# A change to a kernel

A Trainium2 kernel in raw Bass. Each change is traced through the code before it is run; then its result is given, and at the end why.

## The inputs

From the reference program:

~~~python
D_MODEL = 1024
BATCH = 1
SEQ = 128
DEPTH = 1
DEC_BATCH = 1
DEC_SEQ = 512
PAST_LEN = 128
GRID_W = 64
HEAD_DIM = 64
NA_HEADS = D_MODEL // (2 * HEAD_DIM)
DIFF_HEADS = D_MODEL // (4 * HEAD_DIM)
NA_WIDTH = NA_HEADS * HEAD_DIM
DIFF_WIDTH = DIFF_HEADS * 2 * HEAD_DIM
MIX_WIDTH = NA_WIDTH + DIFF_WIDTH
QKV_WIDTH = 3 * NA_WIDTH + 3 * DIFF_WIDTH
NA_WIN_H = 8
NA_WIN_W = 16
N_EXPERTS = 16
EC_CAPACITY_FACTOR = 2
D_FF = int(math.ceil(8 * D_MODEL / 3 / 128)) * 128
ROPE_THETA = 10000.0
Q_BLOCK = 128
NORM_EPS = 1e-5
NEG_INF = -1e30
DEEPNORM_ALPHA = (2.0 * DEPTH) ** 0.25
DEEPNORM_BETA = (8.0 * DEPTH) ** -0.25
kernel_name = "hybrid_na_diffattn_ec_moe_dit_step"
~~~

The reference program's inputs, by name, type and shape:

~~~text
x_prompt: float32 [1, 128, 1024]
x_sample: float32 [1, 512, 1024]
cache_na_k: float32 [1, 1, 8, 128, 64]
cache_na_v: float32 [1, 1, 8, 128, 64]
cache_diff_k: float32 [1, 1, 4, 2, 128, 64]
cache_diff_v: float32 [1, 1, 4, 128, 128]
c: float32 [1, 1024]
c_ctx: float32 [1024]
w_ada: float32 [1, 1024, 6144]
b_ada: float32 [1, 6144]
w_in: float32 [1, 1024, 3072]
w_out: float32 [1, 1024, 1024]
na_rel_bias: float32 [1, 8, 15, 31]
lambda_q1: float32 [1, 64]
lambda_k1: float32 [1, 64]
lambda_q2: float32 [1, 64]
lambda_k2: float32 [1, 64]
subln_g: float32 [1, 128]
ln1_g: float32 [1, 1024]
ln1_b: float32 [1, 1024]
ln2_g: float32 [1, 1024]
ln2_b: float32 [1, 1024]
w_router: float32 [1, 1024, 16]
w_gate: float32 [1, 16, 1024, 2816]
w_up: float32 [1, 16, 1024, 2816]
w_down: float32 [1, 16, 2816, 1024]
~~~

## The kernel

This version passes the check below. Parts that the changes do not touch are left out, as marked.

~~~python
import math
from contextlib import ExitStack
import numpy as np
import concourse.bass as bass
from concourse import mybir
from concourse.alu_op_type import AluOpType as ALU
F32 = mybir.dt.float32
F32R = mybir.dt.float32r
U32 = mybir.dt.uint32
ACT = mybir.ActivationFunctionType
AX_X = mybir.AxisListType.X
P = 128
D = 1024
KT = D // P
HALF_K = KT // 2
CTX = 128
LAT = 512
TOK = CTX + LAT
TT = TOK // P
# ... lines 20 to 27 left out
NAK = NEAR + CTX
# ... lines 29 to 32 left out
E = 16
CAP_L = 2 * LAT // E
CAP_C = 2 * CTX // E
CAP = CAP_L + CAP_C
STREAM = 96
# ... lines 38 to 41 left out
FPC = 2
NC_F = FT // FPC
# ... lines 44 to 47 left out
PIECES = 3 * NC_F
EXPERT_CHUNKS = E * PIECES
ALPHA = 2.0 ** 0.25
EPS = 1e-5
LAMBDA_INIT = 0.8 - 0.6 * math.exp(-0.3 * 0)
# ... lines 53 to 56 left out
        self.sem, self.k = sem, 0
def build(nc, a):
    ctx = ExitStack()
    with ctx:
        def sem(name):
            return ctx.enter_context(nc.semaphore(name))
        ring = ctx.enter_context(nc.sbuf_tensor("ring", [P, RING, CW], F32))
        ps = ctx.enter_context(nc.psum_tensor("ps", [P, 8, 512], F32))
        mod_rows = nc.dram_tensor("mod_rows", [6, 2, D], F32, kind="Internal").ap()
        x1_rows = nc.dram_tensor("x1_rows", [TOK, D], F32, kind="Internal").ap()
        acc_rows = nc.dram_tensor("acc_rows", [TOK, D], F32, kind="Internal").ap()
        places = [ctx]
        count = [0]
        def take(n, dtype=F32):
            count[0] += 1
            return places[-1].enter_context(nc.sbuf_tensor(f"place{count[0]}", [P, n], dtype))[:, :]
# ... lines 73 to 78 stand in the diff
        modT = take(6 * KT * 2).rearrange("p (m k v) -> p m k v", m=6, k=KT)
        wroute = take(KT * E).rearrange("p (k e) -> p k e", k=KT)
        subg = take(P)
        lam_s = take(8)
        silu_c = take(2 * KT).rearrange("p (k v) -> p k v", k=KT)
        badaT = take(6 * KT).rearrange("p (m k) -> p m k", m=6)
        UNITS = TT * GROUPS
        stat = take(UNITS * 4).rearrange("p (u c) -> p u c", c=4)
        total = take(UNITS * 4).rearrange("p (u c) -> p u c", c=4)
# ... lines 88 to 90 left out
        qna, qdf = (take(GROUPS * TOK).rearrange("p (i t) -> p i t", i=GROUPS) for _ in range(2))
        kna, kdf = (take(GROUPS * (TOK + CTX)).rearrange("p (i t) -> p i t", i=GROUPS) for _ in range(2))
        V = take((TT + 1) * GROUPS * 256).rearrange("p (t i n) -> p t i n", t=TT + 1, i=GROUPS)
        places.append(ctx.enter_context(ExitStack()))
        xH, xL = (take(KT * TOK, F32R).rearrange("p (k t) -> p k t", k=KT) for _ in range(2))
        wHi = take(2 * CW, F32R).rearrange("p (b n) -> p b n", b=2)
        wLo = take(CW, F32R)
        h32 = take(2 * TOK).rearrange("p (b t) -> p b t", b=2)
        silu_rows = take(2 * D).rearrange("p (v d) -> p v d", v=2)
# ... lines 100 to 113 left out
        dve_own = Tally(sem("dve_own"))
# ... lines 115 to 129 left out
        def multiplied(c):
            i, s = c // 3, c % 3
            return (qk_ready, 4 * i + 2 * s + 2) if s < 2 else (v_ready, TT * (i + 1))
        def issue(eng, n):
            if n >= RING:
                eng.wait_ge(*released(n - RING))
            kind, c = stream[n]
            size = 2 * TOK if kind == "x" else CW
            eng.dma_start(ring[:, n % RING, 0:size], SOURCES[kind][c]).then_inc(landed[n % RING], 16)
        def slot(kind, c):
            return place_of[kind, c] % RING
        def arrived(eng, kind, c):
            n = place_of[kind, c]
            eng.wait_ge(landed[n % RING], 16 * (n // RING + 1))
        def chain(ins):
# ... lines 145 to 158 stand in the diff
        lam_tmp = kout[:, 1, 0:2 * HD].rearrange("p (m d) -> p m d", m=2)
        c_landed = sem("c_landed")
        crow_landed = sem("crow_landed")
        const_landed = sem("const_landed")
        cache_landed = sem("cache_landed")
        wide_zero = sem("wide_zero")
        silu_done = sem("silu_done")
        silu_spread = sem("silu_spread")
        ada_added = sem("ada_added")
# ... lines 168 to 182 left out
        CONSTS = [(ident, "ident"), (rotM, "rotM"), (cosT, "cosT"), (sinT, "sinT"), (wroute, "w_router")]
        n_const = len(CONSTS) + 2
        HALVES = ((0, TOK // 2), (TOK // 2, TOK))
        with nc.Block() as block:
            @block.sync
            def _(eng):
# ... lines 189 to 192 left out
                eng.dma_start(silu_rows, a["crows"].partition_broadcast(P)).then_inc(crow_landed, 16)
                eng.dma_start(lam_in, a["lambdas"].partition_broadcast(P)).then_inc(crow_landed, 16)
# ... lines 195 to 198 left out
                eng.dma_start(subg, a["subln_g"].partition_broadcast(P)).then_inc(const_landed, 16)
                n = EARLY + KT // 2
                for i in range(GROUPS):
# ... lines 202 to 204 left out
                    if i == 0:
                        for j in range(GROUPS):
                            eng.dma_start(kna[:, j, TOK:], a["cacheKT"][j, 0]).then_inc(cache_landed, 16)
                            eng.dma_start(kdf[:, j, TOK:], a["cacheKT"][j, 1]).then_inc(cache_landed, 16)
                            eng.dma_start(V[:, TT, j, :], a["cacheV"][j]).then_inc(cache_landed, 16)
# ... lines 210 to 212 left out
            def _(eng):
                for i in range(GROUPS):
                    eng.wait_ge(v_copied, i * TT + 1)
# ... lines 216 to 222 left out
            def _(eng):
                eng.wait_ge(silu_done, 1)
                for n in range(EARLY):
# ... lines 226 to 229 left out
                    for j in range(2):
                        for k in range(KT):
                            mm = eng.matmul(ps[:, 4 + n % 4, j * STREAM:(j + 1) * STREAM], w[:, k, j * P:(j + 1) * P],
                                            silu_w[:, k, :], start=(k == 0), stop=(k == KT - 1))
                    mm.then_inc(ada_used, 1)
                def halves(c):
                    return (x.rearrange("p (k n) -> p k n", k=KT) for x in (wHi[:, c % 2, :], wLo))
                def project(i, g):
                    c, n = 3 * i + g // 2, 4 * i + g
                    wh, wl = halves(c)
                    cols = slice((g % 2) * P, (g % 2 + 1) * P)
                    outs = [ps[:, 2 * (n % 2) + b, 0:TOK // 2] for b in range(2)]
# ... lines 242 to 244 left out
                    for k in range(KT):
                        if n == 0:
                            eng.wait_ge(x_split, k + 1)
                        for out, (t0, t1) in zip(outs, HALVES):
                            eng.matmul(out, wh[:, k, cols], xH[:, k, t0:t1], start=(k == 0), stop=False)
                            eng.matmul(out, wh[:, k, cols], xL[:, k, t0:t1], start=False, stop=False)
                    eng.wait_ge(wlo_done, c + 1)
                    for k in range(KT):
                        for out, (t0, t1) in zip(outs, HALVES):
                            mm = eng.matmul(out, wl[:, k, cols], xH[:, k, t0:t1], start=False, stop=(k == KT - 1))
                    mm.then_inc(qk_ready, 1)
                def values(i, t):
                    c, n = 3 * i + 2, i * TT + t
                    wh, wl = halves(c)
                    out, own = ps[:, 4 + n % 2, 0:256], slice(t * P, (t + 1) * P)
# ... lines 260 to 268 left out
                    for k in range(KT):
                        mm = eng.matmul(out, xH[:, k, own], wl[:, k, :], start=False, stop=(k == KT - 1))
                    mm.then_inc(v_ready, 1)
                for i in range(GROUPS):
# ... lines 273 to 278 left out
                    for n, src in enumerate((qdf, kdf)):
# ... lines 280 to 283 left out
                        eng.matmul(ps[:, 6 + n, :], rotM, src[:, i, CTX:TOK], start=True, stop=True).then_inc(rot_ready, 1)
                    values(i, 3)
                    eng.wait_ge(rot_read, 2 * i + 1)
                    for n, src in enumerate((kna, kdf)):
                        mm = eng.transpose(ps[:, 6, n * P:(n + 1) * P], src[:, i, 0:CTX], ident)
                    mm.then_inc(kctx_ready, 1)
                    values(i, 4)
            @block.scalar
            def _(eng):
# ... lines 293 to 297 left out
                def raw(k):
                    return ring[:, slot("x", k // 2), (k % 2) * TOK:(k % 2 + 1) * TOK]
# ... lines 300 to 308 left out
                for k in range(0, KT, 2):
# ... lines 310 to 313 left out
                    for v, t0, t1 in ((0, 0, CTX), (1, CTX, TOK)):
                        eng.activation(h32[:, 0, t0:t1], raw(k)[:, t0:t1], ACT.Identity,
                                       bias=modT[:, 0, k, v:v + 1], scale=modT[:, 1, k, v:v + 1]).then_inc(h_made, 1)
# ... lines 317 to 320 left out
                def leave(i, g):
# ... lines 322 to 324 left out
                    for b, (t0, t1) in enumerate(HALVES):
                        ins = eng.activation(dst[:, i, t0:t1], ps[:, 2 * (n % 2) + b, 0:TOK // 2], ACT.Copy, scale=sc)
                    ins.then_inc(qk_copied, 1)
                def copy_values(i, t):
                    n = i * TT + t
# ... lines 330 to 352 left out
            def _(eng):
# ... lines 354 to 356 left out
                for n in range(EARLY):
                    eng.wait_ge(ada_used, n + 1)
                    src = ps[:, 4 + n % 4, 0:2 * STREAM].rearrange("p (j c) -> p j c", j=2)[:, :, 0:2]
                    eng.tensor_tensor(flat[:, 2 * n:2 * n + 2, :], src,
                                      b_flat[:, 2 * n:2 * n + 2].unsqueeze(2).broadcast_to([P, 2, 2]), ALU.add
                                      ).then_inc(ada_added, 1)
                eng.wait_ge(ada_added, EARLY)
                eng.tensor_scalar(modT[:, 1], modT[:, 1], 1.0, None, ALU.add).then_inc(mod_done, 1)
                eng.wait_ge(mod_done, 1)
                def raw(k):
                    return ring[:, slot("x", k // 2), (k % 2) * TOK:(k % 2 + 1) * TOK]
                def make(k):
# ... lines 369 to 372 left out
                    for v, t0, t1 in ((0, 0, CTX), (1, CTX, TOK)):
                        eng.tensor_scalar(h32[:, 1, t0:t1], raw(k)[:, t0:t1], modT[:, 1, k, v:v + 1],
                                          modT[:, 0, k, v:v + 1], ALU.mult, ALU.add).then_inc(h_made, 1)
                def make_low(k):
                    eng.wait_ge(th_done, k + 1)
                    eng.tensor_tensor(xL[:, k, :], h32[:, k % 2, :], xH[:, k, :].bitcast(F32), ALU.subtract
                                      ).then_inc(x_split, 1)
                def low(c):
# ... lines 381 to 383 left out
                    eng.tensor_tensor(wLo, ring[:, slot("in", c), :], wHi[:, c % 2, :].bitcast(F32), ALU.subtract
                                      ).then_inc(wlo_done, 1)
                def late(j):
                    arrived(eng, "late", j)
                    w = ring[:, slot("late", j), :].rearrange("p (j d) -> p j d", j=2)
                    for jj in range(2):
                        for v in range(2):
                            ins = eng.tensor_tensor_reduce(junk, w[:, jj, :], silu_rows[:, v, :], 1.0, 0.0, ALU.mult, ALU.add,
                                                           flat[:, 2 * (EARLY + j) + jj, v:v + 1])
                            if jj + v < 2:
                                chain(ins)
# ... lines 395 to 404 left out
                for m in range(2):
                    eng.tensor_tensor_reduce(lam_tmp[:, m, :], lam_in[:, 2 * m, :], lam_in[:, 2 * m + 1, :], 1.0, 0.0,
                                             ALU.mult, ALU.add, lam_s[:, m:m + 1]).then_inc(lam_ready, 1)
                eng.wait_ge(silu_spread, 1)
                for i in range(GROUPS):
# ... lines 410 to 417 left out
                    for n, x in enumerate((qdf, kdf)):
                        eng.wait_ge(rot_ready, 2 * i + n + 1)
                        lat = x[:, i, CTX:TOK]
                        tmp = rtmp[:, n, :]
                        eng.tensor_tensor(tmp, ps[:, 6 + n, :], sinT, ALU.mult).then_inc(rot_read, 1)
                        chain(eng.tensor_tensor(lat, lat, cosT, ALU.mult))
                        eng.wait_ge(rot_read, 2 * i + n + 1)
                        eng.tensor_tensor(lat, lat, tmp, ALU.add).then_inc(rope_done, 1)
# ... lines 426 to 428 left out
                chain(eng.tensor_tensor(rest, rest, b_flat[:, 2 * EARLY:].unsqueeze(2).broadcast_to([P, 6 * KT - 2 * EARLY, 2]),
                                        ALU.add))
                chain(eng.tensor_scalar(modT[:, 4], modT[:, 4], 1.0, None, ALU.add))
                eng.wait_ge(lam_exp, 1)
                chain(eng.tensor_tensor(lam_s[:, 4:5], lam_s[:, 3:4], lam_s[:, 2:3], ALU.subtract))
# ... lines 434 to 437 left out
        PT = take(11 * P).rearrange("p (c n) -> p c n", c=11)
# ... lines 439 to 441 left out
        lnG = take(D)
        lnB = take(D)
# ... lines 444 to 455 left out
        OT = take(D).rearrange("p (k t) -> p k t", k=KT)
# ... lines 457 to 498 left out
        O_BANK, WIDE_BANK = 6, 7
# ... lines 500 to 532 left out
        with nc.Block() as block:
            @block.sync
            def _(eng):
# ... lines 536 to 551 left out
                eng.dma_start(lnG, a["ln1_g"].partition_broadcast(P)).then_inc(ln_landed, 16)
                eng.dma_start(lnB, a["ln1_b"].partition_broadcast(P)).then_inc(ln_landed, 16)
# ... lines 554 to 556 left out
                eng.dma_start(G1, mod_rows[2, 1].partition_broadcast(P)).then_inc(g1_landed[0], 16)
                for k in range(STEPS):
# ... lines 559 to 562 left out
                    if at(k, 6) == TT - 2:
                        eng.wait_ge(wide_read, wide_no["h1", TT - 2] + 1)
                        eng.dma_start(G1, mod_rows[2, 0].partition_broadcast(P)).then_inc(g1_landed[1], 16)
# ... lines 566 to 569 left out
            def _(eng):
                def finish_tab(u):
# ... lines 572 to 574 left out
                    eng.tensor_tensor(tab, far[:, KINDS[t - 1]:KINDS[t - 1] + 1, :].broadcast_to([P, 2, NEAR]), tab,
                                      ALU.subtract).then_inc(tab_done, 1)
# ... lines 577 to 582 left out
                for k in range(STEPS):
# ... lines 584 to 586 left out
                    if s is not None:
# ... lines 588 to 590 left out
                        eng.tensor_tensor(x, x, lnG, ALU.mult).then_inc(x1_gained, 1)
                        eng.wait_ge(x1_gained, s + 1)
                        eng.tensor_tensor(x, x, lnB, ALU.add).then_inc(x1_done, 1)
# ... lines 594 to 596 left out
                    if s is not None:
# ... lines 598 to 600 left out
                        eng.tensor_scalar(x, x, ALPHA, None, ALU.mult).then_inc(x1_scaled, 1)
# ... lines 602 to 607 left out
            def _(eng):
                def scores(u):
# ... lines 610 to 621 left out
                    for m, h in enumerate(sides):
                        mm = eng.matmul(ps[:, 2 * m, NAK:NAK + CTX], qdf[h, i, own], kdf[h, i, keys], start=True, stop=True)
                    mm.then_inc(s_ready, 1)
                    if t:
                        for m, h in enumerate(sides):
                            mm = eng.matmul(ps[:, 2 * m + 1, :], qdf[h, i, own], kdf[h, i, CTX:TOK], start=True, stop=True)
                        mm.then_inc(s_ready, 1)
# ... lines 629 to 633 left out
                def turn_p(u, n):
# ... lines 635 to 641 left out
                    src = probs(u, part, t)
                    first = 0 if n < 3 else 3
                    for c in range(cs):
                        mm = eng.transpose(ps[:, bank, c * P:(c + 1) * P], src[:, (first + c) * P:(first + c + 1) * P], ident)
                    mm.then_inc(t_ready, 1)
                def turn_tile(name, s, half, src):
                    bank = turn_bank((name, s, half))
                    for c in range(4):
                        k = half * 4 + c
                        mm = eng.transpose(ps[:, bank, c * P:(c + 1) * P], src[:, k * P:(k + 1) * P], ident)
                    mm.then_inc(t_ready, 1)
# ... lines 653 to 672 left out
                def weigh_all(u):
# ... lines 674 to 676 left out
                    for c in range(cs):
                        v = V[:, (c if c else TT) if t else 0, i, P:2 * P]
                        mm = eng.matmul(ps[:, O_BANK, P:2 * P], PT[:, 6 + c, :], v, start=(c == 0), stop=(c == cs - 1))
                    mm.then_inc(o_ready, 1)
# ... lines 681 to 685 left out
                def project(s, half, ks):
# ... lines 687 to 689 left out
                    for j in ks:
# ... lines 691 to 694 left out
                        mm = eng.matmul(ps[:, WIDE_BANK, :], OT[:, j, :], w, start=(j == 0), stop=(j == KT - 1))
                        if s == TT - 1 and j % HALF_K == HALF_K - 1:
                            mm.then_inc(out_used, 1)
                    if s < TT - 1 and ks[-1] == KT - 1:
                        mm.then_inc(half_ready, 1)
                eng.wait_ge(cache_landed, 48 * GROUPS)
                eng.wait_ge(mod_copied, 1)
                eng.transpose(ps[0:12 * KT, WIDE_BANK, 0:P], mod_c, ident).then_inc(mod_turned, 1)
                for k in range(STEPS):
# ... lines 704 to 726 left out
                    if s is not None:
                        eng.wait_ge(aff_done, s + 1)
                        wide_bank(("a", s))
                        eng.transpose(ps[0:E, WIDE_BANK, 0:P], aff[:, ORDER[s], :], ident).then_inc(aff_turned, 1)
# ... lines 731 to 737 left out
                    if s is not None:
                        eng.wait_ge(t_copied, turn_no["x", s, 1] + 1)
                        wide_bank(("r", s))
                        for j in range(KT):
                            mm = eng.matmul(ps[:, WIDE_BANK, 0:E], h2T[:, j, :], wroute[:, j, :],
                                            start=(j == 0), stop=(j == KT - 1))
                        mm.then_inc(logit_ready, 1)
                eng.wait_ge(spot_done, 1)
                eng.transpose(ps[0:CAP, WIDE_BANK, 0:E], best[0:E], ident[0:E, 0:E])
                eng.transpose(ps[0:CAP, WIDE_BANK, E:2 * E], spotF[0:E], ident[0:E, 0:E]).then_inc(slots_turned, 1)
            @block.scalar
            def _(eng):
                def exp(u, part):
                    t, i = unit(u)
                    eng.wait_ge(max_done, 4 * u + (3 if part % 2 == 0 else 4))
                    eng.activation(probs(u, part, t), columns(part, t), ACT.Exp, bias=stat[:, u, part:part + 1],
                                   scale=-1.0 if part < 2 else 1.0, accum_out=total[:, u, part:part + 1]
# ... lines 755 to 764 left out
                for k in range(STEPS):
# ... lines 766 to 780 left out
                    if s is not None:
                        eng.wait_ge(rms_sq, s + 1)
                        eng.activation(rms[:, 1, 4 * s:4 * s + 4], rms[:, 0, 4 * s:4 * s + 4], ACT.Sqrt).then_inc(rms_rt, 1)
# ... lines 784 to 793 left out
                    if s is not None:
                        eng.wait_ge(var_ready, s + 1)
                        eng.activation(bnag[:, 2:3], bnag[:, 1:2], ACT.Sqrt).then_inc(std_ready, 1)
                    s = at(k, 7)
                    if s is not None:
# ... lines 799 to 801 left out
                        for half in range(2):
                            use = turn_no["x", s, half]
                            eng.wait_ge(t_ready, use + 1)
                            for c in range(4):
                                j = 4 * half + c
                                ins = eng.activation(h2T[:, j, :], ps[:, 4 + use % 2, c * P:(c + 1) * P], ACT.Identity,
                                                     bias=modT[:, 3, j, v:v + 1], scale=modT[:, 4, j, v:v + 1])
                            ins.then_inc(t_copied, 1)
                    s = at(k, 10)
                    if s is not None:
                        t = ORDER[s]
                        eng.wait_ge(wide_read, wide_no["r", s] + 1)
                        eng.activation(aff[:, t, :], aff[:, t, :], ACT.Exp, accum_out=asum[:, t:t + 1]).then_inc(aff_exp, 1)
            @block.vector
            def _(eng):
                def maxima(u):
# ... lines 818 to 820 left out
                    for m in range(2):
                        src, out = columns(m, t), stat[:, u, m:m + 1]
                        if t:
                            eng.wait_ge(tab_done, u + 1)
                            eng.tensor_tensor_reduce(src, src, tabs[:, u % 3, m, :], 1.0, 3e38, ALU.add, ALU.min,
                                                     out).then_inc(max_done, 1)
                        else:
                            eng.tensor_reduce(out, src, AX_X, ALU.min).then_inc(max_done, 1)
# ... lines 829 to 833 left out
                def combine(u):
                    t, i = unit(u)
                    eng.wait_ge(p_done, 4 * u + 4)
                    chain(eng.reciprocal(rec[:, u, :], total[:, u, :]))
                    chain(eng.tensor_scalar(rec[:, u, 3:4], rec[:, u, 3:4], total[:, u, 2:3], lam_s[:, 4:5], ALU.mult, ALU.mult))
                    eng.scalar_tensor_tensor(out=probs(u, 2, t), in0=probs(u, 3, t), scalar=rec[:, u, 3:4],
                                             in1=probs(u, 2, t), op0=ALU.mult, op1=ALU.add).then_inc(a_done, 1)
                def outputs(u):
# ... lines 842 to 846 left out
                    src = ps[:, O_BANK, :]
                    for m in range(2):
                        c0 = i * P + m * HD
                        eng.tensor_scalar(O[:, s % 2, c0:c0 + HD], src[:, m * HD:(m + 1) * HD], rec[:, u, m:m + 1], None,
                                          ALU.mult)
                    eng.tensor_scalar(O[:, s % 2, LAT + i * P:LAT + (i + 1) * P], src[:, P:2 * P], rec[:, u, 2:3], None,
                                      ALU.mult).then_inc(o_done, 1)
                def heads(s, h):
                    return O[:, s % 2, LAT + h * P:LAT + (h + 1) * P]
                def squares(s):
                    eng.wait_ge(o_done, GROUPS * (s + 1))
                    for h in range(GROUPS):
                        ins = eng.tensor_tensor_reduce(scr[:, 0:P], heads(s, h), heads(s, h), 1.0 / P, EPS, ALU.mult, ALU.add,
                                                       rms[:, 0, 4 * s + h:4 * s + h + 1])
                        if h < GROUPS - 1:
                            chain(ins)
                    ins.then_inc(rms_sq, 1)
                def scale_heads(s):
                    eng.wait_ge(rms_rt, s + 1)
                    chain(eng.reciprocal(rms[:, 2, 4 * s:4 * s + 4], rms[:, 1, 4 * s:4 * s + 4]))
                    for h in range(GROUPS):
                        ins = eng.scalar_tensor_tensor(out=heads(s, h), in0=heads(s, h),
                                                       scalar=rms[:, 2, 4 * s + h:4 * s + h + 1], in1=subg,
                                                       op0=ALU.mult, op1=ALU.mult)
                    ins.then_inc(o_scaled, 1)
                def gated(s, half):
                    cols = slice(half * 512, (half + 1) * 512)
                    x = x1[:, s % 3, cols]
                    eng.wait_ge(g1_landed[0], 16)
                    if s == TT - 1:
                        eng.wait_ge(g1_landed[1], 16)
                    if s < TT - 1:
# ... lines 879 to 881 left out
                    eng.tensor_tensor(scr, ps[:, WIDE_BANK, :], G1[:, cols], ALU.mult).then_inc(wide_read, 1)
                    eng.wait_ge(x_landed[s % 3], 16 * (s // 3 + 1))
                    eng.wait_ge(wide_read, wide_no[f"h{half}", s] + 1)
                    chain(eng.scalar_tensor_tensor(out=x, in0=x, scalar=ALPHA, in1=scr, op0=ALU.mult, op1=ALU.add))
                def moments(s):
                    x = x1[:, s % 3, :]
                    for c in range(2):
                        chain(eng.bn_stats(bnst[:, c, :], x[:, c * 512:(c + 1) * 512]))
                    chain(eng.bn_aggr(bnag[:, 0:2], bnst))
                    eng.tensor_scalar(bnag[:, 1:2], bnag[:, 1:2], EPS, None, ALU.add).then_inc(var_ready, 1)
                def normalise(s):
                    x = x1[:, s % 3, :]
                    eng.wait_ge(std_ready, s + 1)
                    chain(eng.reciprocal(bnag[:, 3:4], bnag[:, 2:3]))
                    eng.tensor_scalar(x, x, bnag[:, 0:1], bnag[:, 3:4], ALU.subtract, ALU.mult).then_inc(norm_done, 1)
                def shift_logits(s):
                    t = ORDER[s]
                    eng.wait_ge(logit_ready, s + 1)
                    logits = ps[:, WIDE_BANK, 0:E]
                    chain(eng.tensor_reduce(amax[:, t:t + 1], logits, AX_X, ALU.max))
                    eng.tensor_scalar(aff[:, t, :], logits, amax[:, t:t + 1], None, ALU.subtract).then_inc(wide_read, 1)
                def share(s):
                    t = ORDER[s]
                    eng.wait_ge(aff_exp, s + 1)
                    chain(eng.reciprocal(asum[:, t:t + 1], asum[:, t:t + 1]))
                    eng.tensor_scalar(aff[:, t, :], aff[:, t, :], asum[:, t:t + 1], None, ALU.mult).then_inc(aff_done, 1)
                def keep_shares(s):
                    t = ORDER[s]
                    eng.wait_ge(aff_turned, s + 1)
                    src = ps[0:E, WIDE_BANK, 0:P]
                    if t == 0:
                        ins = eng.tensor_copy(affT[0:E, 0:CTX], src)
                    else:
                        dst = affT[0:E, CTX:TOK].rearrange("p (r w) -> p r w", w=GRID)
                        ins = eng.tensor_copy(dst[:, :, (t - 1) * TILE_COLS:t * TILE_COLS],
                                              src.rearrange("p (w r) -> p r w", r=ROWS))
                    ins.then_inc(wide_read, 1)
                    eng.wait_ge(wide_read, wide_no["a", s] + 1)
                def pick(t0, t1, s0):
                    w = affT[0:E, t0:t1]
                    chain(eng.max(best[0:E, s0:s0 + 8], w))
                    chain(eng.max_index(spot[0:E, s0:s0 + 8], best[0:E, s0:s0 + 8], w))
                    chain(eng.match_replace(w, best[0:E, s0:s0 + 8], w, -1.0))
                eng.tensor_copy(mod_c.rearrange("p (m v k) -> p m v k", m=6, v=2), modT.rearrange("p m k v -> p m v k")
                                ).then_inc(mod_copied, 1)
                chain(eng.tensor_scalar(subg, subg, 1.0 - LAMBDA_INIT, None, ALU.mult))
                eng.wait_ge(mod_turned, 1)
                eng.tensor_copy(mod_r[0:12 * KT], ps[0:12 * KT, WIDE_BANK, 0:P]).then_inc(rows_copied, 1)
                picked = 0
                for k in range(STEPS):
# ... lines 932 to 952 left out
                        keep_shares(at(k, 11))
                    if any(at(k - r, 11) == TT - 2 for r in range(4)):
                        for r in range(picked, picked + 2):
                            pick(CTX, TOK, 8 * r)
                        picked += 2
                for r in range(picked, CAP_L // 8):
                    pick(CTX, TOK, 8 * r)
                for r in range(CAP_C // 8):
                    pick(0, CTX, CAP_L + 8 * r)
# ... lines 962 to 969 stand in the diff
        lnG = take(D)
        lnB = take(D)
        sc2_rows, sh2_rows, g2_rows = (take(D) for _ in range(3))
        wH, wL = (take(SPLITS * CW, F32R).rearrange("p (b n) -> p b n", b=SPLITS) for _ in range(2))
        xH, xL = (take(2 * KT * CAP, F32R).rearrange("p (e k s) -> p e k s", e=2, k=KT) for _ in range(2))
        hH, hL = (take(FT * CAP, F32R).rearrange("p (f s) -> p f s", f=FT) for _ in range(2))
        Xg = take(2 * D).rearrange("p (b d) -> p b d", b=2)
        Ysb = take(2 * D).rearrange("p (b d) -> p b d", b=2)
# ... lines 978 to 983 stand in the diff
        x_scaled = sem("x_scaled")
        x_moved = sem("x_moved")
        x_turned = sem("x_turned")
        xh_done = sem("xh_done")
        xsplit_done = sem("xsplit_done")
        wh_done = sem("wh_done")
        piece_used = sem("piece_used")
        silu_ready = sem("silu_ready")
        h_ready = sem("h_ready")
        ht_ready = sem("ht_ready")
        hh_done = sem("hh_done")
        hsplit_done = sem("hsplit_done")
# ... lines 996 to 1009 stand in the diff
                for p in range(PIECES):
                    yield e, p, e * PIECES + p
        with nc.Block() as block:
            @block.sync
            def _(eng):
                for rows, m in ((sc2_rows, 4), (sh2_rows, 3), (g2_rows, 5)):
                    eng.dma_start(rows[0:CAP_L], mod_rows[m, 1].partition_broadcast(CAP_L)).then_inc(rows_landed, 16)
                    eng.dma_start(rows[CAP_L:CAP], mod_rows[m, 0].partition_broadcast(CAP_C)).then_inc(rows_landed, 16)
                eng.dma_start(lnG, a["ln2_g"].partition_broadcast(P)).then_inc(ln2_landed, 16)
# ... lines 1019 to 1031 stand in the diff
                    if e >= 2:
                        eng.wait_ge(x_turned, 2 * (e - 1))
                    eng.indirect_dma_start(Xg[0:CAP, e % 2, :], None, x1_rows,
                                           bass.IndirectOffsetOnAxis(idxT[0:CAP, e:e + 1], 0)).then_inc(x_gathered, 16)
                    eng.wait_ge(x_gathered, 16 * (e + 1))
                    x = Xg[0:CAP, e % 2, :]
                    eng.wait_ge(rows_landed, 16 * 6)
                    eng.tensor_tensor(x, x, sc2_rows[0:CAP], ALU.mult).then_inc(x_scaled, 1)
                    eng.wait_ge(x_scaled, e + 1)
# ... lines 1041 to 1047 stand in the diff
                    eng.wait_ge(y_scaled, e + 1)
                    if e >= 1:
                        eng.wait_ge(y_added, 16 * e)
                    eng.indirect_dma_start(acc_rows, bass.IndirectOffsetOnAxis(idxT[0:CAP, e:e + 1], 0), y, None,
# ... lines 1052 to 1057 stand in the diff
                    eng.wait_ge(x_moved, e + 1)
                    if e or half:
                        eng.wait_ge(xsplit_done, 2 * e + half)
                    for k in range(HALF_K):
                        kk = half * HALF_K + k
                        mm = eng.transpose(ps[:, X_BANK, k * CAP:(k + 1) * CAP], Xg[0:CAP, e % 2, kk * P:(kk + 1) * P],
                                           ident[0:CAP, 0:CAP])
                    mm.then_inc(x_turned, 1)
                def turn_h(Q):
                    eng.wait_ge(h_ready, Q + 1)
                    if Q >= 2:
                        eng.wait_ge(hsplit_done, Q - 1)
                    for f in range(FPC):
                        mm = eng.transpose(ps[:, TURN_BANKS[Q % 2], f * P:f * P + CAP],
                                           hid[0:CAP, Q % 2, f * P:(f + 1) * P], ident[0:CAP, 0:CAP])
                    mm.then_inc(ht_ready, 1)
                turn_x(0, 0)
                turn_x(0, 1)
                for e, p, n in each_piece():
                    b = n % SPLITS
                    if p < LAST:
                        q, half = p // 2, p % 2
                        Q = e * NC_F + q
# ... lines 1081 to 1084 left out
                        out = ps[0:CAP, UP_BANKS[Q % 3], :]
# ... lines 1086 to 1092 left out
                        for k in range(HALF_K):
                            kk = half * HALF_K + k
                            mm = eng.matmul(out, xH[:, e % 2, kk, :], wL[:, b, k * 512:(k + 1) * 512],
                                            start=False, stop=(kk == KT - 1))
                    else:
# ... lines 1098 to 1102 left out
                        for f in range(FPC):
                            for d in range(2):
                                w = wH[:, b, f * D + d * 512:f * D + (d + 1) * 512]
                                out = ps[0:CAP, 4 + d, :]
                                eng.matmul(out, hH[:, c * FPC + f, :], w, start=(c == 0 and f == 0), stop=False)
                                eng.matmul(out, hL[:, c * FPC + f, :], w, start=False, stop=False)
                        eng.wait_ge(chunk_used, n + 1)
                        for f in range(FPC):
                            for d in range(2):
                                mm = eng.matmul(ps[0:CAP, 4 + d, :], hH[:, c * FPC + f, :],
                                                wL[:, b, f * D + d * 512:f * D + (d + 1) * 512],
                                                start=False, stop=(c == NC_F - 1 and f == FPC - 1))
                    mm.then_inc(piece_used, 1)
                    if p % 2 == 0 and 4 <= p <= LAST + 2:
# ... lines 1117 to 1122 stand in the diff
                    eng.wait_ge(x_turned, H + 1)
                    e, half = H // 2, H % 2
                    eng.activation(xH[:, e % 2, half * HALF_K:(half + 1) * HALF_K, :].rearrange("p k s -> p (k s)"),
                                   ps[:, X_BANK, 0:HALF_K * CAP], ACT.Copy).then_inc(xh_done, 1)
                def leave_y(e):
                    eng.wait_ge(piece_used, (e + 1) * PIECES)
                    if e >= 2:
                        eng.wait_ge(y_added, 16 * (e - 1))
                    eng.activation(Ysb[0:CAP, e % 2, :], ps[0:CAP, 4:6, :].rearrange("p b n -> p (b n)"), ACT.Copy,
                                   scale=gT[0:CAP, e:e + 1]).then_inc(y_copied, 1)
                split_x(0)
                split_x(1)
                for e, p, n in each_piece():
                    arrived(eng, "exp", n)
                    if n >= SPLITS:
                        eng.wait_ge(piece_used, n - SPLITS + 1)
                    eng.activation(wH[:, n % SPLITS, :], ring[:, slot("exp", n), :], ACT.Copy
                                   ).then_inc(wh_done, 1)
                    if p % 2 == 1 and 5 <= p <= LAST + 3:
                        q = (p - 5) // 2
                        Q = e * NC_F + q
                        eng.wait_ge(piece_used, e * PIECES + 2 * q + 2)
                        if Q >= 2:
                            eng.wait_ge(h_ready, Q - 1)
                        eng.activation(sg[0:CAP, Q % 2, :], ps[0:CAP, UP_BANKS[Q % 3], 0:256], ACT.Silu
                                       ).then_inc(silu_ready, 1)
                    if p % 2 == 0 and 8 <= p <= LAST + 6:
                        q = (p - 8) // 2
                        Q = e * NC_F + q
                        eng.wait_ge(ht_ready, Q + 1)
                        src = ps[:, TURN_BANKS[Q % 2], 0:256].rearrange("p (f s) -> p f s", f=FPC)
                        eng.activation(hH[:, q * FPC:(q + 1) * FPC, :], src[:, :, 0:CAP], ACT.Copy).then_inc(hh_done, 1)
                    if e + 1 < E and p in (LAST + 5, LAST + 9):
# ... lines 1156 to 1165 stand in the diff
                    eng.wait_ge(xh_done, H + 1)
                    e, half = H // 2, H % 2
                    ks = slice(half * HALF_K, (half + 1) * HALF_K)
                    eng.tensor_tensor(xL[:, e % 2, ks, :].rearrange("p k s -> p (k s)"), ps[:, X_BANK, 0:HALF_K * CAP],
                                      xH[:, e % 2, ks, :].rearrange("p k s -> p (k s)").bitcast(F32), ALU.subtract
                                      ).then_inc(xsplit_done, 1)
                split_x(0)
                split_x(1)
                for e, p, n in each_piece():
                    eng.wait_ge(wh_done, n + 1)
                    eng.tensor_tensor(wL[:, n % SPLITS, :], ring[:, slot("exp", n), :],
                                      wH[:, n % SPLITS, :].bitcast(F32), ALU.subtract).then_inc(chunk_used, 1)
                    if p % 2 == 1 and 5 <= p <= LAST + 3:
                        Q = e * NC_F + (p - 5) // 2
# ... lines 1180 to 1182 left out
                        eng.tensor_tensor(hid[0:CAP, Q % 2, :], sg[0:CAP, Q % 2, :],
                                          ps[0:CAP, UP_BANKS[Q % 3], 256:512], ALU.mult).then_inc(h_ready, 1)
                    if p % 2 == 0 and 8 <= p <= LAST + 6:
                        q = (p - 8) // 2
                        Q = e * NC_F + q
                        eng.wait_ge(hh_done, Q + 1)
                        src = ps[:, TURN_BANKS[Q % 2], 0:256].rearrange("p (f s) -> p f s", f=FPC)
                        eng.tensor_tensor(hL[:, q * FPC:(q + 1) * FPC, :], src[:, :, 0:CAP],
                                          hH[:, q * FPC:(q + 1) * FPC, :].bitcast(F32), ALU.subtract
                                          ).then_inc(hsplit_done, 1)
# ... lines 1193 to 1204 stand in the diff
    i, r = np.divmod(np.arange(P), ROWS)
    j, s = np.divmod(np.arange(NEAR), ROWS)
    row = s[None, :] - r[:, None] + WIN_H - 1
    tabs = []
    for shift in SHIFTS:
        col = np.clip(shift + j[None, :] - i[:, None], 1 - WIN_W, WIN_W - 1) + WIN_W - 1
        tabs.append(rpb[:, row, col].transpose(1, 0, 2))
    return np.stack(tabs, axis=0)
def constants():
    j = np.arange(P)
    rot = np.zeros((P, P), np.float32)
# ... lines 1216 to 1220 left out
    t = by_column(np.arange(LAT))
    half = HD // 2
    inv = (np.float32(10000.0) ** (-np.arange(0, half, 2, dtype=np.float32) / np.float32(half))).astype(np.float32)
    ang_r = (t // GRID).astype(np.float32)[:, None] * inv[None, :]
    ang_c = (t % GRID).astype(np.float32)[:, None] * inv[None, :]
    ang = np.concatenate([ang_r, ang_r, ang_c, ang_c], axis=1).astype(np.float32)
    cos = np.concatenate([np.cos(ang).T, np.cos(ang).T], axis=0)
    sin = np.concatenate([np.sin(ang).T, np.sin(ang).T], axis=0)
    w = np.arange(GRID)
    c0 = np.clip(w - WIN_W // 2, 0, GRID - WIN_W)
    inside = (w[None, :] >= c0[:, None]) & (w[None, :] < c0[:, None] + WIN_W)
    away = np.where(inside, 0.0, FAR).astype(np.float32)
    far = []
    for kind in range(3):
        b = KINDS.index(kind)
# ... lines 1236 to 1241 stand in the diff
        "sinT": np.ascontiguousarray(sin, dtype=np.float32),
        "far": np.stack(far, axis=0),
    }
def kernel(**inputs):
    import concourse.bacc as bacc
    from concourse.bass_utils import run_bass_kernel_spmd
    x = {k: np.asarray(v) for k, v in inputs.items()}
    def rows_to_chunks(w, cols):
        return w.reshape(KT, P, -1, cols).transpose(2, 1, 0, 3)
    tokens = np.concatenate([x["x_prompt"][0], by_column(x["x_sample"][0])], axis=0)
    w_in = x["w_in"][0].reshape(KT, P, 6, GROUPS, P)
    w_in = np.stack([w_in[:, :, [0, 1]], w_in[:, :, [3, 4]], w_in[:, :, [2, 5]]], axis=0)
    w_in = w_in.transpose(4, 0, 2, 1, 3, 5).reshape(3 * GROUPS, P, CW)
    gate_up = np.stack([x["w_gate"][0].reshape(E, 2, KT // 2, P, NC_F, 256),
                        x["w_up"][0].reshape(E, 2, KT // 2, P, NC_F, 256)], axis=0)
    gate_up = gate_up.transpose(1, 5, 2, 4, 3, 0, 6).reshape(E, 2 * NC_F, P, CW)
    down = x["w_down"][0].reshape(E, NC_F, FPC, P, D).transpose(0, 1, 3, 2, 4).reshape(E, NC_F, P, CW)
    w_exp = np.concatenate([gate_up, down], axis=1).reshape(EXPERT_CHUNKS, P, CW)
# ... lines 1260 to 1264 left out
    arrays.update({
        "x": tokens.reshape(TT, P, D),
        "xT": tokens.reshape(TOK, KT // 2, 2, P).transpose(1, 3, 2, 0).reshape(KT // 2, P, 2 * TOK),
        "cvecs": np.stack([x["c_ctx"], x["c"][0]], axis=0).reshape(2, KT, P).transpose(2, 1, 0),
        "b_ada": x["b_ada"][0].reshape(6, KT, P).transpose(2, 0, 1),
        "w_ada": rows_to_chunks(x["w_ada"][0][:, :EARLY * 256], 256).reshape(EARLY, P, CW),
        "w_late": x["w_ada"][0][:, EARLY * 256:].reshape(D, -1, 2, P).transpose(1, 3, 2, 0).reshape(LATE_PER * GROUPS, P, CW),
        "crows": np.stack([x["c_ctx"], x["c"][0]], axis=0),
# ... lines 1273 to 1275 left out
        "w_router": x["w_router"][0].reshape(KT, P, E).transpose(1, 0, 2),
        "near_bias": near_bias(x["na_rel_bias"][0]),
        "lambdas": np.stack([x["lambda_q1"][0], x["lambda_k1"][0], x["lambda_q2"][0], x["lambda_k2"][0]], axis=0),
        "subln_g": x["subln_g"][0],
        "ln1_g": x["ln1_g"][0], "ln1_b": x["ln1_b"][0], "ln2_g": x["ln2_g"][0], "ln2_b": x["ln2_b"][0],
        "cacheKT": np.stack([k_na, k_df], axis=1),
        "cacheV": np.concatenate([v_na, v_df], axis=2),
# ... lines 1283 to 1285 left out
    for name, value in arrays.items():
        value = np.ascontiguousarray(value)
        feed[f"in_{name}"] = value
        aps[name] = nc.dram_tensor(f"in_{name}", value.shape, mybir.dt.from_np(value.dtype), kind="ExternalInput").ap()
    for name, shape in (("y", (TT, P, D)), ("k_new", (GROUPS, CTX, 256)), ("v_new", (GROUPS, CTX, 256))):
# ... lines 1291 to 1294 left out
    y_prompt = y[0].reshape(1, CTX, D)
    y_sample = y[1:].reshape(1, LAT, D)
# ... lines 1297 to 1301 left out
~~~

## The check

Each version is built for the chip and then run in the instruction-level simulator with its race detector on. The run must end, and the outputs must be finite and agree with the reference within bounds. A version can fail by a data race, a semaphore race, a deadlock, NaN or inf, wrong values, a read of memory that it has not written, or a refusal by the build. The simulator fills memory that was never written with NaN and refuses most reads of bytes that still belong to an earlier tile. The race detector takes semaphore waits and drains, with what follows from them, as order. Queue order serves between TensorE's matmuls and transposes, except in the row-tile case below; on another engine it does not order a compute instruction's write after an earlier compute instruction's read, whatever the distance. It also counts as data races, when nothing orders them, two engines on one PSUM bank and 32-partition quadrant, reads included; two matmuls from different row tiles of one tiling mode into one bank and quadrant; and two Pool instructions in which different Q7 cores both read or both write the same 16 partitions, the cores being counted from each operand's start partition. A wait on an engine's compute instruction covers its earlier compute instructions. Most reads of SBUF or PSUM bytes last written under another tensor's name are refused, padding included.

## Change 1, to the kernel above

~~~diff
--- before.py
+++ after.py
@@ -73,6 +73,7 @@
         ident = take(P)
         gT = take(E)
         idxT = take(E, U32)
+        idxF = take(1)
         bnst = take(12).rearrange("p (a c) -> p a c", a=2)
         bnag = take(4)
         places.append(ctx.enter_context(ExitStack()))
@@ -145,14 +146,6 @@
             ins.then_inc(dve_own.sem, 1)
             dve_own.k += 1
             nc.vector.wait_ge(dve_own.sem, dve_own.k)
-        def layer_norm(eng, x, var_sem, std_sem, t):
-            for c in range(2):
-                chain(eng.bn_stats(bnst[:, c, :], x[:, c * 512:(c + 1) * 512]))
-            chain(eng.bn_aggr(bnag[:, 0:2], bnst))
-            eng.tensor_scalar(bnag[:, 1:2], bnag[:, 1:2], EPS, None, ALU.add).then_inc(var_sem, 1)
-            eng.wait_ge(std_sem, t + 1)
-            chain(eng.reciprocal(bnag[:, 3:4], bnag[:, 2:3]))
-            chain(eng.tensor_scalar(x, x, bnag[:, 0:1], bnag[:, 3:4], ALU.subtract, ALU.mult))
         silu_w = rtmp.rearrange("p b n -> p (b n)")[:, 0:KT * STREAM].rearrange("p (k v) -> p k v", k=KT)
         junk = rtmp.rearrange("p b n -> p (b n)")
         lam_in = kout[:, 0, :].rearrange("p (m d) -> p m d", m=4)
@@ -962,8 +955,9 @@
                 eng.tensor_scalar(spotF[0:E, 0:CAP_L], spot[0:E, 0:CAP_L], float(CTX), None, ALU.add)
                 eng.tensor_copy(spotF[0:E, CAP_L:CAP], spot[0:E, CAP_L:CAP]).then_inc(spot_done, 1)
                 eng.wait_ge(slots_turned, 1)
+                chain(eng.tensor_copy(idxT[0:CAP], ps[0:CAP, WIDE_BANK, E:2 * E]))
                 chain(eng.tensor_copy(gT[0:CAP], ps[0:CAP, WIDE_BANK, 0:E]))
-                chain(eng.tensor_copy(idxT[0:CAP], ps[0:CAP, WIDE_BANK, E:2 * E]))
+                chain(eng.tensor_copy(idxF[0:CAP], ps[0:CAP, WIDE_BANK, 2 * E - 1:2 * E]))
         places.pop().close()
         places.pop().close()
         places.pop().close()
@@ -978,6 +972,9 @@
         hid = take(2 * 256).rearrange("p (b n) -> p b n", b=2)
         sg = take(2 * 256).rearrange("p (b n) -> p b n", b=2)
         facc = take(TT * D).rearrange("p (t d) -> p t d", t=TT)
+        onehot = take(TOK)
+        deps = take(1)
+        lnS = take(4 * TT).rearrange("p (c t) -> p c t", c=4)
         rows_landed = sem("rows_landed")
         ln2_landed = sem("ln2_landed")
         x_gathered = sem("x_gathered")
@@ -996,14 +993,22 @@
         y_copied = sem("y_copied")
         y_scaled = sem("y_scaled")
         y_added = sem("y_added")
-        var2_ready = sem("var2_ready")
-        std2_ready = sem("std2_ready")
+        iota_landed = sem("iota_landed")
+        onehot_done = sem("onehot_done")
+        ylast_done = sem("ylast_done")
+        f_summed = sem("f_summed")
+        mean_part = sem("mean_part")
+        square_part = sem("square_part")
+        std_done = sem("std_done")
+        deps_done = sem("deps_done")
+        f_read = sem("f_read")
         f_landed = [sem(f"f_landed{t}") for t in range(TT)]
         y_done = sem("y_done")
         stored = sem("stored")
         UP_BANKS = (0, 1, 2)
         TURN_BANKS = (3, 6)
         X_BANK = 7
+        SUM_BANKS = (0, 2, 6)
         LAST = 2 * NC_F
         def each_piece():
             for e in range(E):
@@ -1019,13 +1024,15 @@
                 eng.dma_start(lnB, a["ln2_b"].partition_broadcast(P)).then_inc(ln2_landed, 16)
                 for n in range(FIRST + RING, FIRST + EXPERT_CHUNKS):
                     issue(eng, n)
-                eng.wait_ge(y_added, 16 * E)
+                eng.dma_start(onehot[0:CAP], a["iota"].partition_broadcast(CAP)).then_inc(iota_landed, 16)
+                eng.wait_ge(y_added, 16 * (E - 1))
                 for t in range(TT):
                     eng.dma_start(facc[:, t, :], acc_rows[t * P:(t + 1) * P]).then_inc(f_landed[t], 16)
                 for t in range(TT):
-                    eng.wait_ge(y_done, t + 1)
-                    eng.dma_start(a["y"][t], facc[:, t, :]).then_inc(stored, 16)
-                eng.wait_ge(stored, 16 * TT)
+                    for d in range(2):
+                        eng.wait_ge(y_done, 2 * t + d + 1)
+                        eng.dma_start(a["y"][t, :, d * 512:(d + 1) * 512], facc[:, t, d * 512:(d + 1) * 512]).then_inc(stored, 16)
+                eng.wait_ge(stored, 16 * 2 * TT)
             @block.gpsimd
             def _(eng):
                 def fetch(e):
@@ -1041,7 +1048,7 @@
                     eng.tensor_tensor(x, x, sh2_rows[0:CAP], ALU.add).then_inc(x_moved, 1)
                 fetch(0)
                 fetch(1)
-                for e in range(E):
+                for e in range(E - 1):
                     eng.wait_ge(y_copied, e + 1)
                     y = Ysb[0:CAP, e % 2, :]
                     eng.tensor_tensor(y, y, g2_rows[0:CAP], ALU.mult).then_inc(y_scaled, 1)
@@ -1052,6 +1059,7 @@
                                            compute_op=ALU.add).then_inc(y_added, 16)
                     if e + 2 < E:
                         fetch(e + 2)
+                eng.wait_ge(y_added, 16 * (E - 1))
             @block.tensor
             def _(eng):
                 def turn_x(e, half):
@@ -1117,6 +1125,19 @@
                         turn_h(e * NC_F + (p - 4) // 2)
                     if e + 1 < E and p in (LAST + 1, LAST + 5):
                         turn_x(e + 1, (p - LAST - 1) // 4)
+                for t in range(TT):
+                    b = SUM_BANKS[t % 3]
+                    eng.wait_ge(f_landed[t], 16)
+                    if t >= 3:
+                        eng.wait_ge(f_read, t - 2)
+                    for d in range(2):
+                        eng.matmul(ps[:, b + d, :], ident, facc[:, t, d * 512:(d + 1) * 512], start=True, stop=False)
+                        if t == 0:
+                            eng.wait_ge(ylast_done, d + 1)
+                            eng.wait_ge(onehot_done, 1)
+                        mm = eng.matmul(ps[:, b + d, :], onehot[0:CAP, t * P:(t + 1) * P],
+                                        Ysb[0:CAP, 1, d * 512:(d + 1) * 512], start=False, stop=True)
+                    mm.then_inc(f_summed, 1)
             @block.scalar
             def _(eng):
                 def split_x(H):
@@ -1156,10 +1177,18 @@
                         split_x(2 * (e + 1) + (p - LAST - 5) // 4)
                     if e >= 1 and p == 3:
                         leave_y(e - 1)
-                leave_y(E - 1)
+                def summed(t):
+                    return ps[:, SUM_BANKS[t % 3]:SUM_BANKS[t % 3] + 2, :].rearrange("p b n -> p (b n)")
+                eng.wait_ge(deps_done, 1)
                 for t in range(TT):
-                    eng.wait_ge(var2_ready, t + 1)
-                    eng.activation(bnag[:, 2:3], bnag[:, 1:2], ACT.Sqrt).then_inc(std2_ready, 1)
+                    eng.wait_ge(f_summed, t + 1)
+                    eng.activation(Xg[:, 0, :], summed(t), ACT.Identity, scale=-1.0 / D, accum_out=lnS[:, 0, t:t + 1]
+                                   ).then_inc(mean_part, 1)
+                    eng.wait_ge(mean_part, t + 1)
+                    eng.activation(Xg[:, 0, :], summed(t), ACT.Square, bias=lnS[:, 0, t:t + 1], accum_out=lnS[:, 1, t:t + 1]
+                                   ).then_inc(square_part, 1)
+                    eng.wait_ge(square_part, t + 1)
+                    eng.activation(lnS[:, 2, t:t + 1], lnS[:, 1, t:t + 1], ACT.Sqrt, bias=deps).then_inc(std_done, 1)
             @block.vector
             def _(eng):
                 def split_x(H):
@@ -1193,12 +1222,31 @@
                     if e + 1 < E and p in (LAST + 5, LAST + 9):
                         split_x(2 * (e + 1) + (p - LAST - 5) // 4)
                 eng.wait_ge(ln2_landed, 16 * 2)
+                eng.memset(deps, D * EPS).then_inc(deps_done, 1)
+                chain(eng.tensor_scalar(lnG, lnG, math.sqrt(D), None, ALU.mult))
+                eng.wait_ge(iota_landed, 16)
+                eng.tensor_scalar(onehot[0:CAP], onehot[0:CAP], idxF[0:CAP], None, ALU.is_equal).then_inc(onehot_done, 1)
+                eng.wait_ge(rows_landed, 16 * 6)
+                eng.wait_ge(y_added, 16 * (E - 2))
+                eng.wait_ge(piece_used, E * PIECES)
+                for d in range(2):
+                    cols = slice(d * 512, (d + 1) * 512)
+                    eng.scalar_tensor_tensor(out=Ysb[0:CAP, 1, cols], in0=ps[0:CAP, 4 + d, :], scalar=gT[0:CAP, E - 1:E],
+                                             in1=g2_rows[0:CAP, cols], op0=ALU.mult, op1=ALU.mult).then_inc(ylast_done, 1)
                 for t in range(TT):
                     f = facc[:, t, :]
-                    eng.wait_ge(f_landed[t], 16)
-                    layer_norm(eng, f, var2_ready, std2_ready, t)
-                    chain(eng.tensor_tensor(f, f, lnG, ALU.mult))
-                    eng.tensor_tensor(f, f, lnB, ALU.add).then_inc(y_done, 1)
+                    src = ps[:, SUM_BANKS[t % 3]:SUM_BANKS[t % 3] + 2, :].rearrange("p b n -> p (b n)")
+                    eng.wait_ge(mean_part, t + 1)
+                    eng.wait_ge(f_summed, t + 1)
+                    chain(eng.scalar_tensor_tensor(out=f, in0=src, scalar=lnS[:, 0, t:t + 1], in1=lnG,
+                                                   op0=ALU.add, op1=ALU.mult))
+                    eng.wait_ge(std_done, t + 1)
+                    eng.reciprocal(lnS[:, 3, t:t + 1], lnS[:, 2, t:t + 1]).then_inc(f_read, 1)
+                    eng.wait_ge(f_read, t + 1)
+                    for d in range(2):
+                        cols = slice(d * 512, (d + 1) * 512)
+                        eng.scalar_tensor_tensor(out=f[:, cols], in0=f[:, cols], scalar=lnS[:, 3, t:t + 1], in1=lnB[:, cols],
+                                                 op0=ALU.mult, op1=ALU.add).then_inc(y_done, 1)
 def by_column(t):
     return t.reshape((ROWS, GRID) + t.shape[1:]).swapaxes(0, 1).reshape(t.shape)
 def near_bias(rpb):
@@ -1236,6 +1284,7 @@
         near = away[b * TILE_COLS:(b + 1) * TILE_COLS, KEY_COL0[b]:KEY_COL0[b] + KEY_COLS]
         far.append(np.repeat(np.repeat(near, ROWS, axis=0), ROWS, axis=1))
     return {
+        "iota": np.arange(TOK, dtype=np.float32),
         "ident": np.eye(P, dtype=np.float32),
         "rotM": rot,
         "cosT": np.ascontiguousarray(cos, dtype=np.float32),
~~~

### Trace

**Step 1, the hunks in order.**
- `idxF = take(1)` adds a long-lived [P,1] F32 buffer.
- `layer_norm` is removed. It used `bnst` and `bnag`.
- At the end of block 2, the `idxT` copy moves before the `gT` copy, and `idxF[0:CAP]` is copied from `WIDE_BANK` column 2E-1.
- `onehot` [P,640], `deps` [P,1] and `lnS` [P,4,TT] are added.
- `var2_ready` and `std2_ready` give way to nine semaphores. `SUM_BANKS = (0, 2, 6)` is new.
- Sync loads `iota`, waits `y_added` at 16·15, and stores halves on `y_done` 2t+d+1.
- Pool scatters only experts 0..14.
- TensorE adds identity plus one-hot matmuls into banks b and b+1.
- Scalar drops `leave_y(E - 1)` and makes Identity, Square and Sqrt passes.
- Vector builds `onehot`, `deps` and the last Y, then normalises from PSUM.
- The `iota` constant is added.

**Step 2, indices.** CAP_L = 64, CAP_C = 16 and CAP = 80. `spotF[0:E]` is transposed into columns E:2E, so column 2E-1 = 31 is expert 15. `spotF` carries +CTX for latent slots, so `idxF` holds the token row as a float. `onehot[s, tok] = (iota[tok] == idxF[s])`. With `onehot[0:CAP, t*P:(t+1)*P]` as lhsT, the output row is the token and the sum runs over the 80 slots. Shapes are K=80, M=128, N=512, and Ysb slot 15 % 2 = 1 matches. `idxF` is chained and crosses the block's end. Values agree.

**Step 3, are all experts still gathered and added?** `for e in range(E - 1)` ends at e=14. `fetch(e + 2)` runs for e=0..13 and so reaches fetch(15). The last scalar copy is `leave_y(e - 1)` at e=15, p=3, which is leave_y(14) and brings `y_copied` to 15; Pool's last wait is e+1 = 15. Sync waits 240 and Pool produces 15·16 = 240. No wait is orphaned.

**Step 4, is Ysb slot 1 free when Vector writes it?** Its last reader is scatter 13. Scatter e first waits `y_added` at 16·e, so the scatters are serial and 224 = 16·(E-2) means that scatters 0..13 have landed. Vector waits exactly `16 * (E - 2)`. Scatter 14 reads slot 0. The full 16 per DMA is what the Trainium skill's DMA page requires for completion. That wait settles the reuse.

**Step 5, banks 4 and 5 for the last Y.** Vector waits `piece_used, E * PIECES`, which follows the last down matmul. TensorE's later writes go to 0,1; 2,3; 6,7; 0,1; 2,3. Scalar has no later access to 4 or 5. Only one tensor input is in PSUM, with `g2_rows` in SBUF, which is legal.

**Step 6, are the sum banks free on first use?** FT = 22, NC_F = 11, LAST = 22, PIECES = 33. Banks 0..2 were read by Silu and the `hid` product, 3 and 6 by the hH and hL splits, and 7 by split_x. Final down pieces use `hL` for Q=175, whose making follows `hh_done`, `ht_ready`, `h_ready` and `silu_ready`. The waits in front of those matmuls are in left-out lines (1098 to 1102), as are those for xL (1081 to 1084). No changed line alters them.

**Step 7, TensorE tail.** At t=0 it waits `f_landed[0]`, writes bank 0 with start=True from `ident` and `facc`, then waits `ylast_done` 1 and `onehot_done` 1 and adds with start=False. For d=1 it uses bank 1 and `ylast_done` 2. Each group owns its bank. Both operands start at partition 0. At t=3, bank 0 is reused after `f_read` ≥ 1. That increment follows Vector's chained read and `std_done` 1, which follows Square 0. At t=4, `f_read` ≥ 2 plays the same role for banks 2 and 3. Writes are therefore ordered after reads.

**Step 8, Scalar tail.** `deps_done` 1 guards the bias. For t=0 Scalar waits `f_summed` 1, runs Identity over banks 0 and 1 with scale -1/D so that accum is minus the mean, and increments `mean_part` to 1. It waits for that, then runs `eng.activation(Xg[:, 0, :], summed(t), ACT.Square, ...)`, a second read of banks 0 and 1, incrementing `square_part`. Sqrt follows after `square_part`. Xg slot 0's last readers are TensorE's transposes for expert 14, before `f_summed`.

**Step 9, Vector against Scalar on those banks.** Could Vector read the banks while Square does? Vector for t=0 waits `mean_part` 1 and `f_summed` 1, then issues `scalar_tensor_tensor(out=f, in0=src, scalar=lnS[:, 0, t:t + 1], in1=lnG, ...)` with src = banks 0 and 1, all 128 partitions. `mean_part` 1 is exactly what releases Square as well. Vector's wait on `std_done` t+1, which would follow Square, comes only after this instruction. Scalar, in turn, waits on nothing that Vector's read increments. So Square and the Vector read have no path between them in either direction. At t=2 it is banks 6 and 7 on `mean_part` 3; at t=4 banks 2 and 3 on `mean_part` 5. The pattern is identical each trip. The PSUM page of the Trainium skill makes two engines on one bank and quadrant a collision even when both only read, and the check counts it.

**Step 10, the remaining places.** `facc` is overwritten after `f_summed`, hence after TensorE's read. The halves are written after `f_read` t+1 and `lnS[:, 3]`. Stores wait on 2t+d+1, up to 10, and 5·2 increments are made. `stored` reaches 160. Algebra: (x-mean)·lnG·√D / √(Σ(x-mean)²+D·EPS) + lnB is the layer norm. New SBUF is about 2.6 KiB; RING and SPLITS are left out, so the total cannot be formed. The line that joins `constants()` to `arrays` is left out too.

**Step 11, weighing.** Arithmetic, counts and slot reuse hold on the printed lines. One fault remains: at t=0 Scalar's Square and Vector's first `scalar_tensor_tensor` both read PSUM banks 0 and 1, released by the same `mean_part` 1, with nothing ordering them. It is present on every schedule for a detector that works from waits, so the forecast is a data race on a PSUM bank.

Verdict before the run: it fails with a data race (chance of passing: 4 in 100).

### Result

The version failed with a data race.

~~~text
PsumBankConflict: PSUM bank conflict (core 0): DVE READ(ps) and the earlier Activation READ(ps) both use PSUM bank 0, partitions 0-31, and nothing orders them: the earlier instruction is Activation instruction #1238 and engine DVE is only synchronized with Activation instructions through #1237.
Prior Instruction I-17185 : ACT Activation wait:S[mean_part]>=1 out=[dt.float32@place66_set:[[2048, 128], [1, 1024]], dt.float32@place73_set+5:[[20, 128], [1, 1]]] in=[dt.float32@ps_set:[[4096, 128], [1, 1024]], dt.float32@place73_set:[[20, 128], [1, 1]], 1, 0] func=ActivationFunctionType.Square  update:S[square_part]++1
Current Instruction I-19225 : DVE TensorScalarPtr wait:S[f_summed]>=1 out=[dt.float32@place70_set:[[5120, 128], [1, 1024]]] in=[dt.float32@ps_set:[[4096, 128], [1, 1024]], dt.float32@place73_set:[[20, 128], [1, 1]], dt.float32@place55_set:[[1024, 128], [1, 1024]]] op0=AluOpType.add reverse0=False op1=AluOpType.mult reverse1=False apply_transpose=False is_tensor_scalar_addr=False is_scalar_tensor_tensor=True is_tensor_tensor_scan=False negate_second_output=False  update:S[dve_own]++1
~~~

## Trying a fix

Step 9 found this fault: the prior Activation READ is its Square, released by `mean_part`>=1, and the DVE READ is Vector's first `scalar_tensor_tensor`, synchronized only through #1237, one short of #1238. Vector must wait on `square_part`; that one loop line serves every trip.

~~~diff
--- before.py
+++ after.py
@@ -1237,5 +1237,5 @@
                     f = facc[:, t, :]
                     src = ps[:, SUM_BANKS[t % 3]:SUM_BANKS[t % 3] + 2, :].rearrange("p b n -> p (b n)")
-                    eng.wait_ge(mean_part, t + 1)
+                    eng.wait_ge(square_part, t + 1)
                     eng.wait_ge(f_summed, t + 1)
                     chain(eng.scalar_tensor_tensor(out=f, in0=src, scalar=lnS[:, 0, t:t + 1], in1=lnG,
~~~

`square_part` t+1 follows both Scalar reads of the trip's banks, and Square itself waits for `mean_part` t+1, so `lnS[:, 0]` stays ordered. Square needs nothing from Vector's same trip, so no deadlock arises; counts and space are unchanged. What remains is a fault in the later trips or in the final values, which the failed run never reached; the printed waits and algebra support them. Chance of passing: 90 in 100.

The patched version passed the check.

The pass confirms that `square_part` closes the conflict, and the later trips and final values hold as well, though the patched version was not run on a chip. The patch cures the fault: Vector's read now comes after both Scalar reads. It gives up the overlap of Square with Vector's first `scalar_tensor_tensor`. An increment on Vector's read, awaited by Square, would be another place to mend, with the opposite order; it was not tried.

## Why change 1 failed

The deciding rule is that two engines on one PSUM bank and quadrant must be ordered, even when both only read; the check enforces it, and the PSUM page of the Trainium skill states it. Before the change the tail normalised `facc` in SBUF and Scalar took the root of `bnag`, so neither engine read PSUM in that normalisation.

A chip can go wrong too when the two reads overlap in time: the page measured a ScalarE read against a VectorE read on one bank and quadrant as raising `PSUM_COLLISION` and mostly returning wrong data. This kernel on a chip: not run.

The trace in hindsight. The forecast before the first run was right, and step 9 decided it. Recounted: 240 for `y_added`, 224 for slot reuse, 10 increments of `y_done`, 160 for `stored`, and 2,648 bytes of new SBUF per partition before any padding. Step 6 rested partly on left-out waits before the matmuls, and step 10 left the SBUF total and the joining of `constants()` to `arrays` open. The failing run had already reached Vector's first read of the sums, so space was sufficient and `iota` was supplied. The pass of the patched version adds that the reuse of the sum banks, the stores and the algebra of step 10 hold in the simulator.

To carry over. When two engines use the same PSUM bank, list every access to it by engine, reads included, and check that waits order any two from different engines that share a 32-partition quadrant. Two accesses released by the same semaphore value, as here, are not ordered by it.
